# A change to a kernel

A Trainium2 kernel in raw Bass. Each change is traced through the code before it is run; then its result is given, and at the end why.

## The inputs

From the reference program:

~~~python
D_MODEL = 1024
BATCH = 1
SEQ = 512
DEPTH = 1
GRID_W = 64
D_MIX = D_MODEL
EPS = 1e-6
CONV_W = 256
CONV_K = 3
NA_HEADS = 4
NA_DH = 64
NA_W = NA_HEADS * NA_DH
NA_KH = 8
NA_KW = 16
GDN_HEADS = 4
GDN_DK = 128
GDN_DV = 128
GDN_W = GDN_HEADS * GDN_DV
GDN_CONV_K = 3
GDN_CHUNK = 64
GDN_QKV = 2 * GDN_HEADS * GDN_DK + GDN_W
IN_SPLITS = (CONV_W, CONV_W, CONV_W, NA_W, NA_W, NA_W, GDN_QKV, GDN_W, 2 * GDN_HEADS, 2 * GDN_HEADS)
D_IN = 3 * CONV_W + 3 * NA_W + GDN_QKV + GDN_W + 4 * GDN_HEADS
N_GROUPS = 4
EXPERTS_PER_GROUP = 8
N_EXPERTS = N_GROUPS * EXPERTS_PER_GROUP
TOP_K = 2
D_EXPERT = 512
MOE_BLOCK = 256
CHUNK = 64
GM_BLOCK = 128
GM_GROUP_DIM = 128
GM_WIDTH = D_MODEL
GM_GROUPS = GM_WIDTH // GM_GROUP_DIM
HG_DK = 128
HG_DV = 128
HG_HEADS = D_MODEL // 128
HG_KWIDTH = HG_HEADS * HG_DK
HG_WIDTH = HG_HEADS * HG_DV
HG_CHUNK = 16
D_FF = -((-8 * D_MODEL) // (3 * 256)) * 256
PLE_DIM = 256
ALPHA = (2.0 * DEPTH) ** 0.25
BETA = (8.0 * DEPTH) ** -0.25
def setup_inputs(seed=0):
    out = dict(first_inputs(seed))
    for name, value in second_inputs(seed + 1).items():
        if name != "x":
            out[name + "_2"] = value
    for name, value in third_inputs(seed + 2).items():
        if name != "x":
            out[name + "_3"] = value
    return out
def setup_inputs(seed=0):
    import zlib
    import numpy as np
    out = dict(_drawn_inputs(seed))
    spreads = {}
    factors = {'gdn_norm_w': 2.909,
     'router_group_b': 4.058,
     'router_expert_b': 3.47,
     'post_norm1_3': 8.0,
     'conv_b_3': 2.783,
     'conv_ln_g_3': 2.692,
     'conv_b_out_3': 2.743,
     'lambda_q1_3': 8.0,
     'lambda_k1_3': 6.316,
     'head_norm_3': 3.004,
     'pre_norm2_3': 2.756}
    for name, (base, spread) in spreads.items():
        noise = np.random.default_rng([zlib.crc32(name.encode()), seed]).standard_normal(out[name].shape)
        drawn = base * np.exp(spread * noise) if base else spread * noise
        out[name] = __import__('jax').numpy.asarray(drawn.astype(out[name].dtype))
    for name, factor in factors.items():
        out[name] = (out[name] * factor).astype(out[name].dtype)
    return out
~~~

## The kernel

This version passes the check below. Parts that the changes do not touch are left out, as marked.

~~~python
from contextlib import ExitStack
import concourse.bass as bass
from concourse import mybir
ALU = mybir.AluOpType
ACT = mybir.ActivationFunctionType
AX_X = mybir.AxisListType.X
F32 = mybir.dt.float32
R = mybir.dt.float32r
I32 = mybir.dt.int32
U32 = mybir.dt.uint32
P = 128
T = 512
TT = T // P
# ... lines 14 to 26 left out
N_BLK = N_EXP + N_SPILL + 1
N_PAIR = N_BLK // 2
# ... lines 29 to 191 left out
def build(nc, w, out):
    L, order = plan(w)
    ctx = ExitStack()
    with ctx:
        sems = {}
        def sem(name):
            if name not in sems:
                sems[name] = ctx.enter_context(nc.semaphore(name))
            return sems[name]
# ... lines 201 to 229 left out
        A = overlaid("A", [P, 48, T], [48 - PARTS_FROM], PARTS_FROM)
# ... lines 231 to 235 left out
        bank = [ctx.enter_context(nc.psum_tensor(f"bank{i}", [P, 512], F32)) for i in range(8)]
# ... lines 237 to 341 left out
        def split_high(act, s, high, rhs=None, rhs_high=None):
# ... lines 343 to 346 left out
            if rhs is not None:
                act.activation(parts(rhs_high(s.q % 2)), rhs, ACT.Copy)
            act.activation(parts(s.shaped(high(s.q % 2))), s.raw(), ACT.Copy).then_inc(sem("split_high"), 1)
# ... lines 350 to 432 left out
        def high_of(act, dst, src):
            return act.activation(parts(dst), src, ACT.Copy)
# ... lines 435 to 538 left out
        W = lambda i: A[:, i, :]
# ... lines 540 to 615 left out
        def sum_apart_act(act, g):
            act.wait_ge(sem("sums_ready"), g.release[1])
            j = 4 * (g.c0 // 512)
            act.activation(mod_raw[:, j:j + 4], bank[7][:, 0:4], ACT.Copy).then_inc(sem("sums_read"), 1)
        def ada_act(act, g, first=False):
            b = read_tile(act, g.first_tile, first)
            j = 4 * (g.c0 // 512)
            act.activation(mod_raw[:, j:j + 4], b[:, 0:4], ACT.Copy).then_inc(sem("tile_read"), 1)
# ... lines 624 to 719 left out
        def in_act(act):
# ... lines 721 to 728 left out
            for j, tile in enumerate(gdn_tiles):
                split(j + 4)
                if j == 9:
                    act.wait_ge(sem(f"ring_loaded{ab_in.slot}"), 16 * ab_in.load)
                    act.activation(parts(ab_high), ring_tile(ab_in), ACT.Copy).then_inc(sem("ab_high"), 1)
                b = read_tile(act, tile, j == 0)
                act.activation(W(12 + j), b[:], ACT.Copy).then_inc(sem("tile_read"), 1)
# ... lines 736 to 741 left out
            act.activation(ab_rows, b[0:16, :], ACT.Copy).then_inc(sem("tile_read"), 1)
            b = read_tile(act, kv.first_tile)
            act.activation(W(8), b[:], ACT.Copy).then_inc(sem("tile_read"), 1)
            sum_apart_act(act, L["ada6"][0])
            act.wait_ge(sem("ab_turned"), 1)
            act.activation(small[:, 16:80], bank[6][:, 0:64], ACT.Copy).then_inc(sem("ab_here"), 1)
            gdn_softplus_act(act)
            b = read_tile(act, kv.first_tile + 1)
            act.activation(W(9), b[:], ACT.Copy).then_inc(sem("tile_read"), 1)
            split(XQ_AT, XQ_AT + 1)
            for t in range(TT):
                b = read_tile(act, kv.first_tile + 2 + t)
                act.activation(nv[:, t, :], b[:, 0:256], ACT.Copy).then_inc(sem("tile_read"), 1)
# ... lines 755 to 757 left out
            for i, (dst, tile) in enumerate(zip((4, 5, 6, 7, 0, 1, 2, 3), tiles_of(*L["xq_in"], *L["cc_in"]))):
# ... lines 759 to 763 left out
                act.activation(W(dst), b[:], ACT.Copy).then_inc(sem("tile_read"), 1)
# ... lines 765 to 891 left out
        def na_act(act):
            def copy_t(v):
                act.wait_ge(*seen("na_turned", v + 1))
                for s in range(2):
                    ins = act.activation(probs2_t(v, s), turn_bank(s)[:], ACT.Copy)
                ins.then_inc(signal("na_probs_t"), 1)
            def evacuate(v):
# ... lines 899 to 902 left out
                act.activation(W(2 + i)[:, q * P:(q + 1) * P], bank[7 * (1 - v % 2)][:, 0:P], ACT.Copy)\
# ... lines 904 to 987 left out
        def gdn_sums_act(act):
            act.wait_ge(*seen("gate_sums", 1))
            act.activation(small[:, 160:192], bank[4][:, 0:32], ACT.Copy).then_inc(signal("gate_exp"), 1)
# ... lines 991 to 1035 left out
        def gdn_turn_act(act):
            act.wait_ge(*seen("l2_done", 2 * GH))
            for a in range(2):
                ins = act.activation(h[:, 4 * a:4 * a + 4, :].rearrange("p a (g n) -> p (a g) n", n=P), spread(sq("ident"), 16), ACT.Copy, scale=0.0)
            ins.then_inc(sem("intra_zeroed"), 1)
            for i in range(2 * TT):
                act.wait_ge(*seen("kv_turned", i + 1))
                if i < TT:
                    act.activation(W(28 + i), bank[6 + i % 2][:], ACT.Copy).then_inc(signal("kv_tokens"), 1)
                else:
                    lo, hi = 2 * (i - TT), 2 * (i - TT) + 1
                    act.activation(v_step(lo)[OWN[0], :], bank[6 + i % 2][OWN[0], :], ACT.Copy)
                    act.activation(v_step(hi)[OWN[1], :], bank[6 + i % 2][OWN[1], :], ACT.Copy)\
# ... lines 1049 to 1166 left out
        def inverse_act(act, b, d, k):
# ... lines 1168 to 1170 left out
            if got:
                act.wait_ge(*seen("inv_pe", inv_pe_at(b, d, k)))
                act.activation(s(got[0]), got[1], ACT.Copy).then_inc(signal("inv_act"), 1)
# ... lines 1174 to 1292 left out
        def scan_act(act):
            for i in range(GN):
                if i == 1:
                    act.wait_ge(*seen("scan_zero", 2))
                for g in range(2):
# ... lines 1298 to 1300 left out
                    for jj in range(2):
                        j = 2 * g + jj
                        ins = act.activation(v_new[:, j * P:(j + 1) * P], bank[g][:, (2 + jj) * P:(3 + jj) * P], ACT.Copy,
# ... lines 1304 to 1309 left out
                for g in range(2):
                    act.wait_ge(*seen("scan_o", 2 * i + g + 1))
                    act.activation(step_out(i)[:, PAIR(g)], bank[2 + g][:, 0:2 * P], ACT.Copy)\
# ... lines 1313 to 1326 left out
                if j:
                    mixed_low(3 + j)
            mixed_low(7)
        def gdn_out_act(act):
            for j in range(GH):
                act.wait_ge(*seen("gdn_sum", j + 1))
                act.activation(W(16 + j), W(12 + j), ACT.Square).then_inc(signal("gdn_squared"), 1)
            act.preload_act_table(ACT.Ln)
            for j in range(GH):
                act.wait_ge(*seen("gdn_summed", j + 1))
                act.activation(W(20 + j), bank[4 + j][:], ACT.Ln, bias=eps, scale=1.0 / GD)\
                    .then_inc(sem("gdn_logged"), 1)
            act.wait_ge(sem("gdn_logged"), GH)
            for j in range(GH):
                act.activation(W(20 + j), W(20 + j), ACT.Exp, scale=-0.5).then_inc(signal("gdn_std"), 1)
            for j in range(GH):
                act.wait_ge(*seen("y_gdn", j + 1))
                high_of(act, mixed_high(4 + j), W(12 + j)).then_inc(sem("mixed_high"), 1)
        def gdn_out_pe(pe):
            pe.wait_ge(*seen("scan_out", 2 * GN))
            for j in range(GH):
                pe.wait_ge(*seen("gdn_squared", j + 1))
                pe.matmul(bank[4 + j][:], sq("ones"), W(16 + j), start=True, stop=True).then_inc(signal("gdn_summed"), 1)
        def out_pe(pe):
            project_split(pe, out_slices, out_high, mixed_high, lambda k: W(MIXED[k]),
                          first=lambda k: pe.wait_ge(sem("mixed_split"), k + 1),
                          behind=lambda k: norm_sum(pe, "n2", k, TMP))
            norm_sum(pe, "n2", KD - 1, TMP)
        def out_act(act):
            for j in range(KD):
                if j + 2 < len(out_slices):
                    split_high(act, out_slices[j + 2], out_high)
                act.wait_ge(sem("tile_read"), L["out"][0].first_tile + j + 1)
                norm_square(act, "n2", j, X(j), TMP)
        def add_gated(dve, gs, gate, n):
            for j, tile in enumerate(tiles_of(*gs)):
                if j + 2 < len(out_slices):
                    split_low(dve, out_slices[j + 2], out_high)
                b = read_tile(dve, tile, j == 0)
                dve.scalar_tensor_tensor(X(j), b[:], gate(j), X(j), ALU.mult, ALU.add)\
                    .then_inc(sem("tile_read"), 1)
        route_w = A[:, 32, 0:288].rearrange("p (k n) -> p k n", k=KD)
        grp8 = A[:, 33, 0:32]
        gmax8 = A[:, 33, 32:64]
        gidx8 = A[:, 33, 64:96].bitcast(U32)
        emax8 = A[:, 33, 96:128]
        eidx8 = A[:, 33, 128:160].bitcast(U32)
        gsel = A[:, 33, 160:176]
        gneg = A[:, 33, 176:192]
        gexp = A[:, 33, 192:208]
        gtop = A[:, 33, 208:212]
        gid = A[:, 33, 212:216]
        eid = A[:, 33, 216:224]
        r1 = A[:, 33, 224:228]
        r2 = A[:, 33, 228:232]
        gates = A[:, 33, 232:240]
        rank = A[:, 33, 240:248]
        over = A[:, 33, 248:256]
        slot_of = A[:, 33, 256:264]
        pos = A[:, 33, 264:272]
        up_to = A[:, 33, 272:280]
        tok_id = A[:, 33, 296:300]
        n_spill = A[:, 33, 304:336]
        spill_end = A[:, 33, 336:368]
        spill_start = A[:, 33, 368:400]
        by_rank = lambda i: A[:, 37, 32 * i:32 * i + 32]
        r_bonus, r_key, r_order, r_light, r_fold, r_extra, r_off, r_over, r_place = (by_rank(i) for i in range(9))
        of_expert = A[:, 37, 288:384]
        step64 = A[:, 37, 384:392]
        step128 = A[:, 37, 392:417]
        up128 = A[:, 31, 0:P]
        of_token = A[:, 31, P:P + 24]
        wide = A[:, 28:30, :].rearrange("p a n -> p (a n)")
        reached = A[:, 31, 160:360]
        r_above, r_table = A[:, 31, 384:416], A[:, 31, 416:448]
        r_own, r_column = A[:, 31, 448:480], A[:, 31, 480:481]
        tok_row = lambda t: A[:, 20 + 2 * t:22 + 2 * t, :].rearrange("p a n -> p (a n)")
        first_hot = lambda t: A[:, 30, t * P:(t + 1) * P]
        n_pairs = A[:, 33, 400:408]
        pairs_i = A[0:1, 33, 416:417].bitcast(I32)
        last_pair_i = A[0:1, 33, 417:418].bitcast(I32)
        logits = A[:, 34, 0:144]
        el = A[:, 34, 144:272]
        ohs = A[:, 34, 272:400]
        ohs_before = A[:, 32, 288:448]
        table_f = A[:, 34, 400:448]
        table_i = A[0:1, 34, 448:496].bitcast(I32)
        oh = A[:, 35, 0:256]
        prod = A[:, 35, 256:512]
        slot_tok = A[:, 36, 0:N_PAIR].bitcast(U32)
        slot_cur = A[:, 36, 64:66].bitcast(U32)
        slot_pairs = A[:, 36, 128:128 + 2 * N_PAIR]
        slot_now = A[:, 36, 192:194]
        on_pos = lambda i: A[:, 16 + i // 4, (i % 4) * P:(i % 4 + 1) * P]
        on_both = lambda i: A[:, 28:30, i * 32:i * 32 + N_PAIR]
        logit_rows = A[0:36, 30, :]
        def tokens_pe(pe):
            pe.wait_ge(sem("route_in"), 32)
            for k in range(KD):
                pe.wait_ge(*norm_at("n2", "out", k + 1))
                mm = pe.matmul(bank[5][0:36, :], route_w[:, k, :], Hn(k), start=(k == 0), stop=(k == KD - 1))
            mm.then_inc(sem("logit_rows"), 1)
            for i in range(2 * TT):
                if i == 1:
                    pe.wait_ge(sem("logit_rows_here"), 1)
                    for t in range(TT):
                        mm = pe.transpose(bank[4][:, 36 * t:36 * t + 36], logit_rows[:, t * P:(t + 1) * P],
                                          sq("ident")[0:36, 0:36])
                    mm.then_inc(sem("logits_here"), 1)
                if i >= 2:
                    pe.wait_ge(sem("tok_rows_ready"), i - 1)
                for k in range(4):
                    kk = 4 * (i % 2) + k
                    mm = pe.transpose(bank[6 + i % 2][:, k * P:(k + 1) * P], Hn(kk)[:, (i // 2) * P:(i // 2 + 1) * P],
                                      sq("ident"))
                mm.then_inc(signal("tok_turned"), 1)
            pe.wait_ge(*seen("route_oh", 1))
            pe.matmul(bank[4][:, 0:160], sq("ones"), ohs_before, start=True, stop=False)
            mm = pe.matmul(bank[4][:, 0:128], sq("before"), ohs, start=False, stop=True)
            mm.then_inc(signal("route_cum"), 1)
            pe.wait_ge(sem("route_keys"), 1)
            pe.matmul(bank[5][:, 64:96], sq("ones")[0:32, :], r_above[0:32, :], start=True, stop=True)\
                .then_inc(sem("route_ranked"), 1)
            pe.wait_ge(sem("route_places"), 1)
            pe.matmul(bank[5][:, 96:128], sq("ones")[0:32, :], r_table[0:32, :], start=True, stop=True)\
                .then_inc(sem("route_tabled"), 1)
            keep_busy(pe, 6, 0)
            pe.wait_ge(sem("first_hot"), 1)
            pe.wait_ge(sem("tok_rows_ready"), 2 * TT)
            for k in range(KD):
                for t in range(TT):
                    mm = pe.matmul(bank[2 + k // 4][:, (k % 4) * P:(k % 4 + 1) * P], tok_row(t)[:, k:D:KD],
                                   first_hot(t), start=(t == 0), stop=(t == TT - 1))
                if k % 4 == 3:
                    mm.then_inc(sem("first_rows"), 1)
            pe.wait_ge(*seen("route_place", 1))
            for i in range(2 * TT):
                mm = pe.matmul(bank[5][:, 0:2 * N_PAIR], on_pos(i), on_both(i), start=(i == 0), stop=(i == 2 * TT - 1))
            mm.then_inc(signal("slot_tokens"), 1)
        def tokens_act(act):
            act.wait_ge(*seen("y_gdn", GH))
            rw = A[:, 32, 0:288].rearrange("p (k n) -> p k n", k=KD)
            act.dma_start(rw[:, :, 0:4], w["router_group_w"].rearrange("(k p) n -> p k n", p=P))\
                .then_inc(sem("route_in"), 16)
            act.dma_start(rw[:, :, 4:36], w["router_expert_w"].rearrange("(k p) n -> p k n", p=P))\
                .then_inc(sem("route_in"), 16)
        def tokens_act2(act):
            act.wait_ge(sem("logit_rows"), 1)
            act.activation(logit_rows, bank[5][0:36, :], ACT.Copy).then_inc(sem("logit_rows_here"), 1)
            for i in range(2 * TT):
                if i == 5:
                    act.wait_ge(*seen("route_sub", 1))
                    act.activation(gexp, gexp, ACT.Exp).then_inc(signal("route_exp"), 1)
                act.wait_ge(*seen("tok_turned", i + 1))
                act.activation(W(20 + i), bank[6 + i % 2][:], ACT.Copy).then_inc(sem("tok_rows_ready"), 1)
            act.wait_ge(sem("tok_rows_ready"), 2 * TT)
            act.dma_start(tok_rows.rearrange("(t p) n -> p t n", p=P),
                          A[:, 20:28, :].rearrange("p (t a) n -> p t (a n)", t=TT)).then_inc(sem("tok_out"), 16)
            act.wait_ge(*seen("route_diff", 1))
            act.activation(r1, r1, ACT.Exp).then_inc(signal("route_exp"), 1)
        def route_dve(dve):
            step = ordered(dve, "route_dve")
            iota = square_iota
            dve.tensor_scalar(step64, iota[:, 0:8], float(CAP), None, ALU.mult)
            dve.tensor_scalar(step128, iota[:, 0:N_PAIR + 1], float(P), None, ALU.mult)
            dve.tensor_scalar(up128, iota, float(P), None, ALU.subtract)
            step(dve.tensor_scalar(r_bonus, iota[:, 0:32], -1.0, None, ALU.mult))
            for i, far in enumerate((1.0, -1.0)):
                dve.memset(r_bonus[:, i:i + 1], far * 2.0 ** 20)
            for t in range(TT):
                step(dve.tensor_scalar(tok_id[:, t:t + 1], part_id[:, 0:1], float(P * t), None, ALU.add))
            dve.wait_ge(sem("logits_here"), 1)
            raw = bank[4][:, 0:144].rearrange("p (t n) -> p t n", t=TT)
            rg, re = row("router_group_b", 4), row("router_expert_b", 32)
            t4 = lambda ap: ap.rearrange("p (t n) -> p t n", t=TT)
            step(dve.tensor_tensor(t4(logits[:, 0:16]), raw[:, :, 0:4], spread(rg, TT), ALU.add))
            step(dve.tensor_tensor(t4(logits[:, 16:144]), raw[:, :, 4:36], spread(re, TT), ALU.add))
            step(dve.memset(grp8, -BIG))
            step(dve.tensor_copy(t4(grp8)[:, :, 0:4], t4(logits[:, 0:16])))
            for t in range(TT):
                s8 = slice(8 * t, 8 * t + 8)
                step(dve.max(gmax8[:, s8], grp8[:, s8]))
                step(dve.max_index(gidx8[:, s8], gmax8[:, s8], grp8[:, s8]))
            step(dve.tensor_copy(gid, t4(gidx8)[:, :, 0]))
            step(dve.tensor_tensor(t4(gsel), spread(iota[:, 0:4], TT), spread(gid, 4, at=2), ALU.is_equal))
            dve.tensor_tensor(t4(gexp), t4(logits[:, 0:16]), spread(t4(gmax8)[:, :, 0], 4, at=2),
                              ALU.subtract).then_inc(signal("route_sub"), 1)
            dve.wait_ge(*seen("route_exp", 1))
            step(dve.tensor_reduce(gtop, t4(gexp), AX_X, ALU.add))
            step(dve.reciprocal(gtop, gtop))
            step(dve.tensor_scalar(gneg, gsel, BIG, BIG, ALU.mult, ALU.subtract))
            g8 = lambda ap: ap.rearrange("p (g n) -> p g n", n=EPG)
            step(dve.tensor_tensor(g8(el), g8(logits[:, 16:144]), spread(gsel, EPG, at=2), ALU.mult))
            step(dve.tensor_tensor(g8(el), g8(el), spread(gneg, EPG, at=2), ALU.add))
            for t in range(TT):
                s8 = slice(8 * t, 8 * t + 8)
                step(dve.max(emax8[:, s8], el[:, 32 * t:32 * t + 32]))
                step(dve.max_index(eidx8[:, s8], emax8[:, s8], el[:, 32 * t:32 * t + 32]))
            step(dve.tensor_copy(eid.rearrange("p (t n) -> p t n", t=TT), t4(eidx8)[:, :, 0:2]))
            dve.tensor_tensor(r1, t4(emax8)[:, :, 1], t4(emax8)[:, :, 0], ALU.subtract).then_inc(signal("route_diff"), 1)
            e32 = lambda ap: ap.rearrange("p (s n) -> p s n", n=32)
            step(dve.tensor_tensor(e32(oh), spread(iota[:, 0:32], 8), spread(eid, 32, at=2), ALU.is_equal))
            ohk = oh.rearrange("p (t k n) -> p t k n", t=TT, k=2)
            step(dve.tensor_tensor(t4(ohs), ohk[:, :, 0, :], ohk[:, :, 1, :], ALU.add))
            ob = lambda t: ohs_before[:, 32 * t:32 * t + 32]
            oc = lambda t: ohs[:, 32 * t:32 * t + 32]
            dve.memset(ob(0), 0.0)
            step(dve.tensor_copy(ob(1), oc(0)))
            for t in range(2, TT):
                step(dve.tensor_tensor(ob(t), ob(t - 1), oc(t - 1), ALU.add))
            dve.tensor_tensor(ob(TT), ob(TT - 1), oc(TT - 1), ALU.add).then_inc(signal("route_oh"), 1)
            dve.wait_ge(*seen("route_exp", 2))
            step(dve.tensor_scalar(r2, r1, 1.0, None, ALU.add))
            step(dve.reciprocal(r2, r2))
            step(dve.tensor_tensor(gates[:, 0:4], r2, gtop, ALU.mult))
            step(dve.tensor_tensor(gates[:, 4:8], gates[:, 0:4], r1, ALU.mult))
            dve.wait_ge(*seen("route_cum", 1))
            pk = prod.rearrange("p (t k n) -> p t k n", t=TT, k=2)
            for k in range(2):
                step(dve.tensor_tensor(pk[:, :, k, :], ohk[:, :, k, :], t4(bank[4][:, 0:128]), ALU.mult))
            step(dve.tensor_reduce(rank, e32(prod), AX_X, ALU.add))
            cnt = bank[4][:, 128:160]
            step(dve.scalar_tensor_tensor(r_key, cnt, 32.0, r_bonus, ALU.mult, ALU.add))
            step(dve.tensor_tensor(r_own, r_key, sq("ident")[:, 0:32], ALU.mult))
            step(dve.tensor_reduce(r_column, r_own, AX_X, ALU.add))
            dve.tensor_scalar(r_above, r_key, r_column, None, ALU.is_lt).then_inc(sem("route_keys"), 1)
            dve.wait_ge(sem("route_ranked"), 1)
            r_order = bank[5][:, 64:96]
            step(dve.tensor_scalar(r_light, r_order, 15.5, None, ALU.is_gt))
            step(dve.tensor_scalar(r_fold, r_order, -1.0, 15.5, ALU.mult, ALU.add))
            step(dve.scalar_tensor_tensor(r_fold, r_order, 15.5, r_fold, ALU.subtract, ALU.max))
            step(dve.scalar_tensor_tensor(r_place, r_fold, -2.0, r_light, ALU.mult, ALU.add))
            step(dve.tensor_scalar(r_place, r_place, float(N_EXP - 1), None, ALU.add))
            step(dve.tensor_tensor(r_own, r_place, sq("ident")[:, 0:32], ALU.mult))
            step(dve.tensor_reduce(r_column, r_own, AX_X, ALU.add))
            dve.tensor_scalar(r_table, iota[:, 0:32], r_column, tok_id[:, 0:1], ALU.is_equal, ALU.mult)\
                .then_inc(sem("route_places"), 1)
            step(dve.tensor_scalar(r_extra, r_fold, 15.0 - N_UNEVEN, CAP / 2.0, ALU.is_gt, ALU.mult))
            step(dve.scalar_tensor_tensor(r_extra, r_fold, 15.0, r_extra, ALU.is_lt, ALU.mult))
            step(dve.scalar_tensor_tensor(r_off, r_extra, float(CAP), r_light, ALU.add, ALU.mult))
            step(dve.scalar_tensor_tensor(r_over, r_light, 2.0 * CAP, r_extra, ALU.mult, ALU.add))
            base, away, above = (of_expert[:, 32 * i:32 * i + 32] for i in range(3))
            step(dve.scalar_tensor_tensor(above, r_off, -2.0, r_over, ALU.mult, ALU.add))
            step(dve.scalar_tensor_tensor(base, r_fold, -float(P), r_off, ALU.mult, ALU.add))
            dve.wait_ge(sem("route_tabled"), 1)
            dve.tensor_copy(table_i[:, 0:32], bank[5][0:1, 96:128]).then_inc(sem("route_table"), 1)
            step(dve.scalar_tensor_tensor(r_over, cnt, float(CAP), above, ALU.subtract, ALU.subtract))
            step(dve.tensor_tensor(prod.rearrange("p (e n) -> p e n", n=8), spread(r_over, 8, at=2), spread(step64, 32),
                                   ALU.is_gt))
            step(dve.tensor_reduce(n_spill, prod.rearrange("p (e n) -> p e n", n=8), AX_X, ALU.add))
            step(dve.tensor_tensor_scan(spill_end, sq("ones")[:, 0:32], n_spill, 0.0, ALU.mult, ALU.add))
            step(dve.tensor_tensor(spill_start, spill_end, n_spill, ALU.subtract))
            step(dve.scalar_tensor_tensor(away, spill_start, float(CAP), above, ALU.mult, ALU.subtract))
            step(dve.tensor_tensor(away, away, base, ALU.subtract))
            each = wide[:, 0:768].rearrange("p (s a n) -> p s a n", s=8, a=3)
            step(dve.tensor_tensor(each, spread(e32(oh), 3, at=2),
                                   spread(of_expert.rearrange("p (a n) -> p a n", a=3), 8), ALU.mult))
            got = of_token.rearrange("p (s a) -> p s a", s=8)
            step(dve.tensor_reduce(got, each, AX_X, ALU.add))
            step(dve.scalar_tensor_tensor(over, rank, float(CAP), got[:, :, 2], ALU.subtract, ALU.is_ge))
            step(dve.tensor_tensor(over, over, got[:, :, 1], ALU.mult))
            step(dve.scalar_tensor_tensor(slot_of, rank, 15.5 * P, got[:, :, 0], ALU.add, ALU.add))
            step(dve.tensor_tensor(slot_of, slot_of, over, ALU.add))
            for t in range(TT):
                step(dve.tensor_scalar(first_hot(t), iota, slot_of[:, 2 * t:2 * t + 1], None, ALU.is_equal))
            for t in range(TT):
                ins = dve.scalar_tensor_tensor(first_hot(t), iota, slot_of[:, 2 * t + 1:2 * t + 2], first_hot(t),
                                               ALU.is_equal, ALU.add)
            ins.then_inc(sem("first_hot"), 1)
            reach = reached.rearrange("p (s n) -> p s n", s=8)
            step(dve.tensor_tensor(reach, spread(slot_of, N_PAIR + 1, at=2), spread(step128, 8), ALU.is_ge))
            step(dve.tensor_reduce(up_to, reach, AX_X, ALU.add))
            step(dve.scalar_tensor_tensor(pos, up_to, -float(P), slot_of, ALU.mult, ALU.add))
            pair_all = A[:, 28, 0:256].rearrange("p (i n) -> p i n", i=2 * TT)[:, :, 0:N_PAIR]
            gate_all = A[:, 29, 0:256].rearrange("p (i n) -> p i n", i=2 * TT)[:, :, 0:N_PAIR]
            by_kind = lambda ap: ap.rearrange("p (t k) n -> p t k n", k=2)
            dve.tensor_tensor(A[:, 16:18, :].rearrange("p a n -> p (a n)").rearrange("p (i n) -> p i n", n=P),
                              spread(up128, 2 * TT), spread(pos, P, at=2), ALU.is_equal)
            step(dve.tensor_tensor(pair_all, reach[:, :, 0:N_PAIR], reach[:, :, 1:N_PAIR + 1], ALU.subtract))
            for k in range(2):
                step(dve.tensor_tensor(by_kind(gate_all)[:, :, k, :], by_kind(pair_all)[:, :, k, :],
                                       spread(gates[:, 4 * k:4 * k + 4], N_PAIR, at=2), ALU.mult))
            tok2 = spread(spread(tok_id, 2, at=2), N_PAIR, at=3)
            dve.tensor_tensor(by_kind(pair_all), by_kind(pair_all), tok2, ALU.mult).then_inc(signal("route_place"), 1)
            step(dve.tensor_scalar(n_pairs, iota[:, 0:8], 2.0, None, ALU.mult))
            step(dve.tensor_scalar(n_pairs, n_pairs, spill_end[:, 31:32], None, ALU.is_lt))
            step(dve.tensor_reduce(rank[:, 0:1], n_pairs, AX_X, ALU.add))
            step(dve.tensor_scalar(pairs_i, rank[0:1, 0:1], float(N_EXP // 2), None, ALU.add))
            step(dve.tensor_scalar(last_pair_i, rank[0:1, 0:1], float(N_EXP // 2 - 1), None, ALU.add))
            dve.wait_ge(*seen("slot_tokens", 1))
            step(dve.tensor_copy(slot_pairs.rearrange("p (i c) -> p c i", c=2),
                                 bank[5][:, 0:2 * N_PAIR].rearrange("p (c i) -> p c i", c=2)))
            dve.tensor_copy(slot_tok, bank[5][:, 0:N_PAIR]).then_inc(signal("route_done"), 1)
            dve.wait_ge(*seen("route_done", 1))
            row0 = lambda ap: ap[0:1]
            e32s = row0(wide)[:, 0:512].rearrange("p (s n) -> p s n", n=32)
            step(dve.tensor_tensor(e32s, spread(row0(iota)[:, 0:16], 32, at=2), spread(row0(spill_end), 16), ALU.is_ge))
            step(dve.tensor_reduce(row0(table_f)[:, 32:48], e32s, AX_X, ALU.add))
            step(dve.tensor_scalar(row0(table_f)[:, 32:48], row0(table_f)[:, 32:48], float(N_EXP - 1), None, ALU.min))
            dve.tensor_copy(table_i[:, 32:48], row0(table_f)[:, 32:48]).then_inc(sem("route_table"), 1)
        moe_w = lambda s, i: (ring[:, i, :] if s == 0 and i < 3 else
                              ring[:, 3, :] if i == 0 else
                              A[:, 8 * (i - 1):8 * i, :].rearrange("p a n -> p (a n)"))
        rows_in = A[:, 16:18, :].rearrange("p a n -> p (a n)")
        rows_t = A[:, 20:22, :].rearrange("p a n -> p (a n)")
        moe_y_hi = A[:, 28:30, :].rearrange("p a n -> p (a n)")
        moe_y_lo = A[:, 30:32, :].rearrange("p a n -> p (a n)")
        slot_hot, token_row = W(25), W(27)
        COMB_BANK = (6, 0, 1, 7)
        moe_first = lambda s: (h[:, :, :] if s == 0 else A[:, 38:46, :]).rearrange("p a n -> p (a n)")
        EVEN = ((0, slice(0, CAP)), (1, slice(CAP, P)))
        UNEVEN = tuple((i // 3, slice(32 * i, 32 * i + 32)) for i in range(4))
        hid, gate_act, hid_t = W(24), W(26), W(23)
        def pairs(eng):
            eng.wait_ge(*seen("route_done", 1))
            return eng.value_load(pairs_i, min_val=N_EXP // 2, max_val=N_PAIR)
        def moe_sync(sp):
            mats = [w[f"expert_w{i}"].rearrange(f"e (p k) n -> e p (k n)", p=P) for i in (1, 3, 2)]
            def load(j, s, e):
                sp.dma_start(moe_w(s, j), e).then_inc(sem(f"moe_w{j}{s}"), 16)
            sp.wait_ge(sem("tile_ready"), L["out"][-1].first_tile + 4)
            for s, j in ((0, 0), (1, 0), (0, 1), (0, 2), (1, 2), (1, 1)):
                load(j, s, mats[j][s])
            sp.wait_ge(sem("route_table"), 1)
            def experts(i):
                return [sp.value_load(table_i[:, bass.ds(2 * i + s, 1)], min_val=0, max_val=N_EXP - 1)
                        for s in range(2)]
            def matrix(j, e):
                return mats[j][bass.ds(e, 1), :, :].rearrange("e p n -> (e p) n")
            def loads(j, es, after):
                sp.wait_ge(sem(f"moe_{('gated', 'upped', 'downed')[j]}"), after)
                for s in range(2):
                    load(j, s, matrix(j, es[s]))
            es = experts(1)
            sp.wait_ge(*seen("tok_turned", 2 * TT))
            for s in range(2):
                sp.dma_start(moe_first(s), matrix(0, es[s])).then_inc(sem(f"moe_first{s}"), 16)
            loads(0, experts(2), 1)
            sp.wait_ge(*seen("route_done", 1))
            last = sp.value_load(last_pair_i, min_val=N_EXP // 2 - 1, max_val=N_PAIR - 1)
            sp.wait_ge(sem("route_table"), 2)
            loads(1, es, 1)
            loads(2, es, 1)
            with sp.Fori(2, last) as i:
                es = experts(i)
                loads(1, es, i)
                loads(2, es, i)
                loads(0, experts(i + 1), i + 1)
            es = experts(last)
            loads(1, es, last)
            loads(2, es, last)
        def moe_pool(pool):
            n = pairs(pool)
            pool.wait_ge(sem("tok_out"), 16)
            pool.sem_inc(sem("moe_rows_turned"), 1)
            with pool.Fori(1, n) as i:
                pool.wait_ge(sem("moe_rows_turned"), i)
                pool.tensor_copy(slot_cur[:, 0:1], slot_tok[:, bass.ds(i, 1)]).then_inc(sem("moe_idx"), 1)
                pool.wait_ge(sem("moe_idx"), i)
                pool.sem_inc(sem("moe_gathers"), 1)
                pool.indirect_dma_start(rows_in, None, tok_rows, bass.IndirectOffsetOnAxis(ap=slot_cur[:, 0:1], axis=0))\
                    .then_inc(sem("moe_rows"), 16)
        def moe_pe(pe):
            pe.sem_inc(sem("moe_comb"), 8)
            def comb(i, outs):
                if outs[0] == 0:
                    pe.wait_ge(sem("moe_y_lo"), i)
                for o in outs:
# ... lines 1695 to 1746 left out
            pair(N_UNEVEN + 1, UNEVEN, EVEN)
            with pe.Fori(N_UNEVEN + 2, n) as i:
                pair(i, EVEN, EVEN)
            down(n, EVEN)
            comb(n, range(KD))
        gain_mean = lambda k: A[:, 18 + k // 4, (k % 4) * P:(k % 4 + 1) * P]
        rstd3, square3 = W(42), W(43)
        def moe_dve(dve):
            n = pairs(dve)
            dve.sem_inc(sem("moe_hid"), 1)
            dve.sem_inc(sem("moe_added"), 11)
            for k in range(KD):
                dve.tensor_scalar(gain_mean(k), sq("mean"), col("final_norm_w", k), None, ALU.mult)
            dve.wait_ge(sem("first_rows"), 2)
            dve.wait_ge(sem("tok_out"), 16)
            for c in range(TT):
                ins = dve.tensor_scalar(head(token_row, c), sq("iota"), float(P * c), None, ALU.add)
            ins.then_inc(sem("moe_token"), 1)
            dve.wait_ge(sem("moe_token"), 1)
            def gate(i):
                dve.wait_ge(sem("moe_silu"), i + 1)
                dve.wait_ge(sem("moe_upped"), i + 1)
                dve.tensor_tensor(hid, gate_act, bank[5][:], ALU.mult).then_inc(sem("moe_hid"), 1)
            def hid_copy(i):
                dve.wait_ge(sem("moe_hid_turned"), i)
                dve.tensor_copy(hid_t, bank[6][:]).then_inc(sem("moe_hid_t"), 1)
            def outward(i):
                hid_copy(i)
                dve.wait_ge(sem("moe_comb"), 8 * i)
                dve.tensor_copy(slot_now, slot_pairs[:, bass.ds(2 * i - 2, 2)]).then_inc(sem("moe_now"), 1)
                dve.wait_ge(sem("moe_now"), i)
                dve.tensor_scalar(parts(slot_hot), token_row, slot_now[:, 0:1], None, ALU.is_equal)
                dve.wait_ge(sem("moe_y_hi"), i)
                for c in range(2):
                    s = slice(c * T, (c + 1) * T)
                    ins = dve.scalar_tensor_tensor(parts(moe_y_lo[:, s]), bank[c][:], slot_now[:, 1:2],
                                                   parts(moe_y_hi[:, s]), ALU.mult, ALU.subtract)
                ins.then_inc(sem("moe_y_lo"), 1)
            def add(i, outs, last=False):
                for o in outs:
                    dve.wait_ge(sem("moe_comb"), 8 * i + (o + 1))
                    dve.scalar_tensor_tensor(X(o), bank[COMB_BANK[o % 4]][:], mod[:, 40 + o:41 + o], X(o),
                                             ALU.mult, ALU.add).then_inc(sem("moe_added"), 1)
                    if last:
                        dve.wait_ge(sem("moe_added"), 8 * i + (o + 4))
                        dve.sem_inc(signal("x_moe"), 1)
            gate(0)
            with dve.Fori(1, n) as i:
                outward(i)
                add(i, range(4))
                gate(i)
                add(i, range(4, KD))
            outward(n)
            add(n, range(KD), last=True)
        def moe_act(act):
            act.sem_inc(sem("moe_rows_t"), 1)
            def rows_copy(i):
                act.wait_ge(sem("moe_rows_turned"), i + 1)
                for c in range(2):
                    ins = act.activation(rows_t[:, c * T:(c + 1) * T], bank[2 + c][:], ACT.Copy)
                ins.then_inc(sem("moe_rows_t"), 1)
            def silu(i):
                act.wait_ge(sem("moe_gated"), i + 1)
                act.wait_ge(sem("moe_hid"), i + 1)
                act.activation(gate_act, bank[4][:], ACT.Silu).then_inc(sem("moe_silu"), 1)
            def out(i):
                act.wait_ge(sem("moe_downed"), i)
                act.wait_ge(sem("moe_now"), i)
                for c in range(2):
                    ins = act.activation(parts(moe_y_hi[:, c * T:(c + 1) * T]), bank[c][:], ACT.Copy, scale=slot_now[:, 1:2])
# ... lines 1817 to 1823 stand in the diff
            n = pairs(act)
            with act.Fori(1, n) as i:
                rows_copy(i)
                out(i)
                silu(i)
            out(n)
            act.sem_inc(sem("moe_written"), 1)
        def combine_pe(pe):
            for k in range(KD):
                pe.wait_ge(*seen("x_moe", k + 1))
                mm = pe.matmul(bank[5][:], gain_mean(k), X(k), start=(k == 0), stop=(k == KD - 1))
            mm.then_inc(sem("norm_mean"), 1)
            for i in range(4):
                pe.wait_ge(sem("n3_paired"), i + 1)
                mm = pe.matmul(bank[6][:], sq("mean"), n3_square(2 * i), start=(i == 0), stop=(i == 3))
            mm.then_inc(sem("norm_summed"), KD)
        n3_square, ln0_square = (lambda k: W(k)), (lambda k: W(8 + k))
        def sum_apart(pe, n, squares, out):
            for k in range(KD):
                pe.wait_ge(*norm_at(n, "squared", k + 1))
                pe.matmul(out[:], sq("mean"), squares(k), start=(k == 0), stop=(k == KD - 1))\
                    .then_inc(sem("norm_summed"), 1)
        def n3_act(act):
            for k in range(KD):
                act.wait_ge(*seen("x_moe", k + 1))
                act.activation(n3_square(k), X(k), ACT.Square).then_inc(sem("norm_squared"), 1)
        def n3_ln0_act(act):
            act.preload_act_table(ACT.Ln)
            for k in range(KD):
                act.wait_ge(*norm_at("ln0", "centered", k + 1))
                act.activation(ln0_square(k), X(k), ACT.Square).then_inc(sem("norm_squared"), 1)
            norm_root(act, "n3", rstd3, eps, bank[6][:])
            for s in gm_slices[:2]:
                split_high(act, s, gm_high)
        square_iota = square[:, SQ["iota"], :]
        part_id = square[:, SQ["part"], :]
        TMP = lambda i: W(44 + i)
        n1_sq, n1_r = (lambda i: W(12 + i)), W(14)
        def block1_sync(sp):
            sp.dma_start(vecs[:, 0:N_COLS], w["vectors"]).then_inc(sem("vectors_in"), 16)
            load_weights(sp, order[:1])
            sp.dma_start(x[:, :, :], w["x"]).then_inc(sem("x_in"), 16)
            load_weights(sp, order[1:8])
            bias_loads(sp)
            load_weights(sp, order[8:L["out"][-1].index + 1])
            moe_sync(sp)
        def load_weights(sp, gs):
            for g in gs:
                if g.held:
                    name, v = g.held.release
                    sp.wait_ge(sem(name), v)
                if g.also:
                    name, v = g.also
                    sp.wait_ge(sem(name) if isinstance(name, str) else name, v)
                sp.dma_start(ring_tile(g), g.src).then_inc(sem(f"ring_loaded{g.slot}"), 16)
        def block1_pe(pe):
            ada = L["ada"]
            pe.wait_ge(sem("squares_in"), 16)
            sum_pe(pe, ada[0])
            norm_pe(pe, "n1", X, n1_sq)
            sum_pe(pe, ada[1])
            ada_pe(pe, ada[2])
            sum_pe(pe, ada[3])
            in_pe(pe)
            na_pe(pe)
            gdn_norm_pe(pe)
            ada_rest_pe(pe)
            gdn_turn_pe(pe)
            mask_rows_pe(pe, 0)
# ... lines 1893 to 2115 left out
        def gmlp_act(act):
# ... lines 2117 to 2133 left out
            for j, tile in enumerate(tiles_of(*L["wa2"])):
                split_high(act, gm_slices[18 + j], gm_high)
                b = read_tile(act, tile)
                act.activation(W(j), b[:], ACT.Copy).then_inc(sem("tile_read"), 1)
# ... lines 2138 to 2387 left out
        def hg_act(act):
# ... lines 2389 to 2401 left out
            def out_copy(j):
                act.wait_ge(*seen("hg_o", j + 1))
                act.activation(W(24 + j), bank[5][:], ACT.Copy).then_inc(signal("hg_out"), 1)
            exps_within(0)
            exps_between(0)
            for j, tile in enumerate(tiles_of(*L["g2"])):
# ... lines 2408 to 2416 left out
                act.activation(W(16 + j), bank[6][:], ACT.Copy).then_inc(signal("hg_ktok"), 1)
# ... lines 2418 to 2501 left out
        def ffn2_act(act):
            for j, tile in enumerate(tiles_of(*L["pg2"])):
# ... lines 2504 to 2508 left out
                if j == 3:
                    for k in range(2):
                        act.wait_ge(*seen("p_turned", k + 1))
                        act.activation(p_t(k), bank[6 + k][:], ACT.Copy).then_inc(signal("p_ready"), 1)
# ... lines 2513 to 2726 left out
        def in3_act(act):
# ... lines 2728 to 2739 left out
            for n, tile in enumerate(rope_tiles):
# ... lines 2741 to 2744 left out
                act.activation(W(14 + n % 2), b[:], ACT.Copy).then_inc(sem("tile_read"), 1)
            for j, g in enumerate(L["v3"]):
                for i in range(3):
                    split_next(32 + 4 * j + i)
                for t in range(TT):
                    b = read_tile(act, g.first_tile + t)
                    act.activation(v3_tok(t)[:, 512 * j:512 * j + 512], b[:], ACT.Copy).then_inc(sem("tile_read"), 1)
# ... lines 2752 to 2908 left out
        def diff_act(act):
# ... lines 2910 to 2919 left out
            def copy_t(u):
# ... lines 2921 to 2924 left out
                act.activation(probs_t(u)[:, 0:n], bank[0][:, 0:n], ACT.Copy).then_inc(signal("diff_probs_t"), 1)
            def rows_of(u):
# ... lines 2927 to 2932 left out
                act.activation(att_rows(q)[:, i * P:(i + 1) * P], o, ACT.Copy, scale=r)
# ... lines 2934 to 3065 left out
        def ff2_out(act, half):
            for j, tile in enumerate(tiles_of(*L["ff2"])[4 * half:4 * half + 4]):
# ... lines 3068 to 3070 left out
                act.activation(W(32 + 4 * half + j), b[:], ACT.Copy).then_inc(sem("tile_read"), 1)
# ... lines 3072 to 3075 left out
        def out3_act(act):
# ... lines 3077 to 3079 left out
            for j, tile in enumerate(tiles_of(*L["wo3"])):
# ... lines 3081 to 3084 left out
                act.activation(W(16 + j), b[:], ACT.Copy).then_inc(sem("tile_read"), 1)
# ... lines 3086 to 3178 left out
        def final_act(act):
            for i in range(2 * TT):
                act.wait_ge(sem("final_turned"), i + 1)
                act.activation(W(i), bank[4 + i % 4][:], ACT.Copy).then_inc(sem("final_copied"), 1)
# ... lines 3183 to 3292 left out
~~~

## The check

Each version is built for the chip and then run in the instruction-level simulator with its race detector on. The run must end, and the outputs must be finite and agree with the reference within bounds. A version can fail by a data race, a semaphore race, a deadlock, NaN or inf, wrong values, a read of memory that it has not written, or a refusal by the build. The simulator fills memory that was never written with NaN and refuses most reads of bytes that still belong to an earlier tile.

## Change 1, to the kernel above

~~~diff
--- before.py
+++ after.py
@@ -1817,7 +1817,7 @@
                 ins.then_inc(sem("moe_y_hi"), 1)
             act.wait_ge(sem("tok_out"), 16)
             for c in range(2):
-                act.wait_ge(sem("first_rows"), 2)
+                act.wait_ge(sem("first_rows"), c + 1)
                 ins = act.activation(rows_t[:, c * T:(c + 1) * T], bank[2 + c][:], ACT.Copy)
             ins.then_inc(sem("moe_rows_t"), 1)
             silu(0)
~~~

### Trace

1. The diff has one hunk, in `moe_act`, in the prologue before `silu(0)`. The loop over `c` waited for `first_rows` at 2 on both trips; it now waits for `c + 1`, so 1 for `c = 0` and 2 for `c = 1`. It touches semaphore `first_rows`, source banks 2 and 3 (`bank[2 + c]`), and destination `rows_t[:, c * T:(c + 1) * T]`. No operand, shape or allocation changes.

2. Who increments `first_rows`? In `tokens_pe`, `for k in range(KD)` runs four matmuls per `k` into `bank[2 + k // 4][:, (k % 4) * P:(k % 4 + 1) * P]`, and `if k % 4 == 3: mm.then_inc(sem("first_rows"), 1)`. With KD = 8, k = 0..3 fill bank 2 and the last matmul of k = 3 brings the value to 1. Then k = 4..7 fill bank 3 and the last matmul of k = 7 brings it to 2.

3. Is the source data complete at value 1? The increment is attached to the matmul itself. The Trainium skill's PSUM page says that an engine-attached update fires on completion, and that matmuls start and complete in program order. At value 1 all 16 matmuls into bank 2 have therefore landed. Columns 0, 128, 256 and 384 all belong to k = 0..3, so `c = 0` reads a finished bank. The trip `c = 1` reads bank 3 at value 2, also finished.

4. Is there a bank conflict? After value 1 the tensor engine writes bank 3 while the scalar engine reads bank 2. These are different banks, so no PSUM collision arises here. The wait also has a single incrementing engine with ordered increments 1 and 2, so no semaphore race shows. The values 1 and 2 are both reached, so the changed waits add no deadlock.

5. What does the copy overwrite? `rows_t = A[:, 20:22, :].rearrange(...)`, so `c = 0` writes `A[:, 20, :]`, 512 columns, and `c = 1` writes `A[:, 21, :]`. Who else reads those blocks at that time? `tok_row = lambda t: A[:, 20 + 2 * t:22 + 2 * t, :]...`, so `tok_row(0)` is exactly `A[:, 20:22, :]`. The two names cover the same bytes.

6. Who reads `tok_row(0)` after `first_rows` reaches 1? The matmul operand is `tok_row(t)[:, k:D:KD]`, columns k, k + 8, and so on to D = 1024: 128 columns. For k = 4, t = 0 these are 4, 12, ..., 1020. The first 64 of them (4 to 508) lie in `A[:, 20, :]`. The same holds for k = 5, 6 and 7. So four matmuls, issued after the one that makes the value 1, still read block 20, while the `c = 0` copy writes all of block 20.

7. Does another edge hold the copy back? `act.wait_ge(sem("tok_out"), 16)` waits for the DMA that stores blocks 20 to 27 to `tok_rows`. It orders the DMA's read before the copy, and says nothing of the matmuls. In `tokens_act2` the last waits are `tok_rows_ready`, which the scalar engine raises itself, and `route_diff`, which the vector engine raises before `route_exp` 2 and well before `first_hot`. Neither follows the k = 4..7 matmuls.

8. Could the vector side supply the order? `moe_dve` waits for `first_rows` at 2 itself, but the scalar engine takes nothing from it before this copy. `silu(0)`, with its waits on `moe_gated` and `moe_hid`, stands after the loop. The old wait for 2 covered both the bank contents and the retirement of the last readers of `tok_row(0)`; the new wait for 1 covers only the first.

9. Does `c = 1` have the same problem? It writes `A[:, 21, :]` after value 2, when all 32 matmuls are complete, so that trip is ordered. The later `rows_copy(i)` waits on `moe_rows_turned` and is unchanged.

10. How does it show? At value 1 the scalar engine may start at once, if `tok_out` is already at 16, and the tensor engine goes straight on to k = 4. Writes of block 20 and reads of block 20 are then unordered. Values in bank 3 might also turn out wrong, but the unordered pair is there on every schedule, since no semaphore path joins it, and the race detector is on. The forecast is a data race in SBUF between the `c = 0` copy into `rows_t` and the k = 4..7 matmuls' reads of `tok_row(0)`.

Verdict before the run: it fails with a data race (chance of passing: 4 in 100).

### Result

The version failed with a data race.

~~~text
RaceCondition: Single-core race (core 0)
WRITE(A) without proper synchronization with prior op READ(A) which is PE instruction #2598, but this WRITE is only synchronized with PE instructions through #2597.
Prior Instruction I-3620 :  PE Matmult out=[dt.float32@bank3_set:[[512, 128], [1, 128]]] in=[dt.float32@A_set+15360:[[24576, 128], [1, 128]], dt.float32@A_set+10244:[[24576, 128], [8, 128]]] start_tensor_calc=True stop_tensor_calc=False tile_size=(128, 128) tile_position=(0, 0) 
Current Instruction I-13900 : ACT Activation wait:S[first_rows]>=1 out=[dt.float32@A_set+10240:[[24576, 128], [1, 512]]] in=[dt.float32@bank2_set:[[512, 128], [1, 512]], 0, 1, 0] func=ActivationFunctionType.Copy 
~~~

## Why change 1 failed

Another version passed the same check. Against the failing version (the hunks that bear on the fault; 3 others are left out):

~~~diff
--- before.py
+++ after.py
@@ -1396,11 +1396,11 @@
         step128 = A[:, 37, 392:417]
         up128 = A[:, 31, 0:P]
         of_token = A[:, 31, P:P + 24]
-        wide = A[:, 28:30, :].rearrange("p a n -> p (a n)")
+        wide = A[:, 20:22, :].rearrange("p a n -> p (a n)")
         reached = A[:, 31, 160:360]
         r_above, r_table = A[:, 31, 384:416], A[:, 31, 416:448]
         r_own, r_column = A[:, 31, 448:480], A[:, 31, 480:481]
-        tok_row = lambda t: A[:, 20 + 2 * t:22 + 2 * t, :].rearrange("p a n -> p (a n)")
+        tok_row = lambda t: A[:, 22 + 2 * t:24 + 2 * t, :].rearrange("p a n -> p (a n)")
         first_hot = lambda t: A[:, 30, t * P:(t + 1) * P]
         n_pairs = A[:, 33, 400:408]
         pairs_i = A[0:1, 33, 416:417].bitcast(I32)
@@ -1478,10 +1478,10 @@
                     act.wait_ge(*seen("route_sub", 1))
                     act.activation(gexp, gexp, ACT.Exp).then_inc(signal("route_exp"), 1)
                 act.wait_ge(*seen("tok_turned", i + 1))
-                act.activation(W(20 + i), bank[6 + i % 2][:], ACT.Copy).then_inc(sem("tok_rows_ready"), 1)
+                act.activation(W(22 + i), bank[6 + i % 2][:], ACT.Copy).then_inc(sem("tok_rows_ready"), 1)
             act.wait_ge(sem("tok_rows_ready"), 2 * TT)
             act.dma_start(tok_rows.rearrange("(t p) n -> p t n", p=P),
-                          A[:, 20:28, :].rearrange("p (t a) n -> p t (a n)", t=TT)).then_inc(sem("tok_out"), 16)
+                          A[:, 22:30, :].rearrange("p (t a) n -> p t (a n)", t=TT)).then_inc(sem("tok_out"), 16)
             act.wait_ge(*seen("route_diff", 1))
             act.activation(r1, r1, ACT.Exp).then_inc(signal("route_exp"), 1)
         def route_dve(dve):
~~~

`rows_t = A[:, 20:22, :]` and `tok_row(0)` are the same bytes. With `act.wait_ge(sem("first_rows"), c + 1)`, the `c = 0` copy into block 20 starts once the k = 3 matmul has raised `first_rows` to 1. PE then goes on with k = 4, t = 0, which reads `tok_row(0)[:, 4:D:KD]`.

The message names that pair. Its operand `A_set+10244` is 20 × 512 + 4, `A_set+15360` is 30 × 512, which is `first_hot(0)`, and its output is bank3. The write is at `A_set+10240`, block 20, from `bank2_set`. The copy is ordered only through #2597, and the read is #2598. `tok_out` orders only the DMA's read. The old wait for 2 also covered these readers.

The repair moves the token rows: `tok_row` starts at block 22, the copies go to `W(22 + i)`, and the DMA reads `A[:, 22:30, :]`. `wide` moves to 20:22. Its use in `each` comes before `first_hot`, which PE awaits before raising `first_rows`. The printed `e32s` also uses `wide`, after `route_done`, and the hunks shown do not settle how that use is kept apart from `rows_t`. This cures the overlap, and the early wait stays.

The deciding rule, that a write must be synchronized with another engine's earlier reads of its destination, is what the message shows for this pair. The Trainium skill's architecture page calls unsynchronised concurrent access a real hazard. A chip could feed wrong token rows to k = 4 to 7 if `tok_out` has landed by then (not run).

The trace in hindsight. The forecast was right. Steps 5 to 7 decided it: the shared blocks 20:22, the reads by k = 4 to 7 after value 1, and a `tok_out` wait that does not cover matmuls. Recounted: 16 matmuls up to value 1, 32 up to value 2, 64 of the 128 columns of k = 4 in block 20, and four t = 0 matmuls still to come. The message confirms the first of those four as the reader and settles that no left-out line orders the pair. The passing version keeps the early wait, which agrees with steps 3 and 4 that bank 2 is complete at value 1.

To carry over. When a wait on a matmul count is lowered because its output bank is finished, check also whether the waiting instruction overwrites operands that later matmuls still read, under whatever other name those bytes have.
